# A change to a kernel

A Trainium2 kernel in raw Bass. Each change is traced through the code before it is run; then its result is given, and at the end why.

## The inputs

From the reference program:

~~~python
D_MODEL = 1024
BATCH = 1
SEQ = 512
DEPTH = 1
MEM_LEN = 256
ROPE_THETA = 10000.0
RMS_EPS = 1e-6
Q_BLOCK = 128
MLA_HEADS = 8
MLA_NOPE = 64
MLA_ROPE = 32
MLA_V = 64
MLA_Q_RANK = 256
MLA_KV_RANK = 128
SWA_HEADS = 8
SWA_KV_HEADS = 2
SWA_HEAD_DIM = 64
SWA_WINDOW = 128
XA_HEADS = 4
XA_HEAD_DIM = 128
N_EXPERTS = 32
TOP_K = 4
D_EXPERT = 1024
SWIGLU_ALPHA = 1.702
SWIGLU_LIMIT = 7.0
MOE_BLOCK = 128
N_BRANCHES = 3
COL_MLA_Q = MLA_Q_RANK
COL_MLA_KV = MLA_KV_RANK
COL_MLA_KR = MLA_ROPE
COL_SWA_Q = SWA_HEADS * SWA_HEAD_DIM
COL_SWA_K = SWA_KV_HEADS * SWA_HEAD_DIM
COL_SWA_V = SWA_KV_HEADS * SWA_HEAD_DIM
COL_XA_Q = XA_HEADS * XA_HEAD_DIM
COL_GATES = N_BRANCHES * D_MODEL
D_IN_PROJ = COL_MLA_Q + COL_MLA_KV + COL_MLA_KR + COL_SWA_Q + COL_SWA_K + COL_SWA_V + COL_XA_Q + COL_GATES
kernel_name = "hybrid_mla_swa_xattn_moe_layer"
_drawn_inputs = setup_inputs
def setup_inputs(seed: int = 0) -> dict:
    key = jax.random.key(seed)
    ks = jax.random.split(key, 32)
    f32 = jnp.float32
    def w(k, shape, fan_in):
        return jax.random.normal(k, shape, f32) * (fan_in ** -0.5)
    def gain(k, shape):
        return 1.0 + 0.05 * jax.random.normal(k, shape, f32)
    def bias(k, shape):
        return 0.01 * jax.random.normal(k, shape, f32)
    L = DEPTH
    return {
        "x": jax.random.normal(ks[0], (BATCH, SEQ, D_MODEL), f32),
        "mem": jax.random.normal(ks[1], (BATCH, MEM_LEN, D_MODEL), f32),
        "positions": jnp.broadcast_to(jnp.arange(SEQ, dtype=jnp.int32), (BATCH, SEQ)),
        "g_mix": gain(ks[2], (L, D_MODEL)),
        "w_in": w(ks[3], (L, D_MODEL, D_IN_PROJ), D_MODEL),
        "g_mla_q": gain(ks[4], (L, MLA_Q_RANK)),
        "w_mla_uq": w(ks[5], (L, MLA_Q_RANK, MLA_HEADS * (MLA_NOPE + MLA_ROPE)), MLA_Q_RANK),
        "g_mla_kv": gain(ks[6], (L, MLA_KV_RANK)),
        "w_mla_ukv": w(ks[7], (L, MLA_KV_RANK, MLA_HEADS * (MLA_NOPE + MLA_V)), MLA_KV_RANK),
        "w_mla_o": w(ks[8], (L, MLA_HEADS * MLA_V, D_MODEL), MLA_HEADS * MLA_V),
        "swa_sinks": 0.5 * jax.random.normal(ks[9], (L, SWA_HEADS), f32),
        "w_swa_o": w(ks[10], (L, SWA_HEADS * SWA_HEAD_DIM, D_MODEL), SWA_HEADS * SWA_HEAD_DIM),
        "g_mem": gain(ks[11], (L, D_MODEL)),
        "w_mem_kv": w(ks[12], (L, D_MODEL, 2 * XA_HEADS * XA_HEAD_DIM), D_MODEL),
        "w_xa_o": w(ks[13], (L, XA_HEADS * XA_HEAD_DIM, D_MODEL), XA_HEADS * XA_HEAD_DIM),
        "b_gate": bias(ks[14], (L, COL_GATES)),
        "w_out": w(ks[15], (L, D_MODEL, D_MODEL), D_MODEL),
        "g_ffn": gain(ks[16], (L, D_MODEL)),
        "w_router": w(ks[17], (L, D_MODEL, N_EXPERTS), D_MODEL),
        "b_router": bias(ks[18], (L, N_EXPERTS)),
        "w_gate_up": w(ks[19], (L, N_EXPERTS, D_MODEL, 2 * D_EXPERT), D_MODEL),
        "b_gate_up": bias(ks[20], (L, N_EXPERTS, 2 * D_EXPERT)),
        "w_down": w(ks[21], (L, N_EXPERTS, D_EXPERT, D_MODEL), D_EXPERT),
        "b_down": bias(ks[22], (L, N_EXPERTS, D_MODEL)),
        "g_final": gain(ks[23], (D_MODEL,)),
    }
def setup_inputs(seed=0):
    import zlib
    import numpy as np
    out = dict(_drawn_inputs(seed))
    spreads = {}
    factors = {'swa_sinks': 6.118, 'b_gate': 18.985, 'b_gate_up': 8.0, 'b_down': 8.0, 'g_mla_q': 3.635}
    for name, (base, spread) in spreads.items():
        noise = np.random.default_rng([zlib.crc32(name.encode()), seed]).standard_normal(out[name].shape)
        drawn = base * np.exp(spread * noise) if base else spread * noise
        out[name] = __import__('jax').numpy.asarray(drawn.astype(out[name].dtype))
    for name, factor in factors.items():
        out[name] = (out[name] * factor).astype(out[name].dtype)
    return out
~~~

## The kernel

This version passes the check below. Parts that the changes do not touch are left out, as marked.

~~~python
from contextlib import ExitStack
import numpy as np
import concourse.bass as bass
from concourse import mybir
P = 128
ALU = mybir.AluOpType
ACT = mybir.ActivationFunctionType
AX = mybir.AxisListType
F32 = mybir.dt.float32
F32R = mybir.dt.float32r
BF16 = mybir.dt.bfloat16
I32 = mybir.dt.int32
U32 = mybir.dt.uint32
D = 1024
# ... lines 15 to 18 left out
KT = D // P
# ... lines 20 to 27 left out
NE, TOPK, DE = 32, 4, 1024
ALPHA, LIMIT = 1.702, 7.0
HALF = DE // 2
# ... lines 31 to 42 left out
PI_SAFE = 3.1415925
NOWHERE = float(2 ** 22)
# ... lines 45 to 50 stand in the diff
    def panel(name, weight, col, n, kt, per, outs):
        ids = []
        for k0 in range(0, kt, per):
            ids.append(len(chunks))
            chunks.append((name, weight, col, n, k0, per))
        panels[name] = dict(ids=ids, per=per, n=n, outs=outs)
# ... lines 57 to 125 left out
def build_layer(nc, x, mem, positions, g_mix, w_in, g_mla_q, w_mla_uq, g_mla_kv, w_mla_ukv, w_mla_o,
# ... lines 127 to 131 left out
    NF = len(chunks)
    U = len(units)
    owner = []
# ... lines 135 to 150 left out
    with ExitStack() as ctx:
# ... lines 152 to 154 left out
        def at(name, shape, dt, kb, extra=0):
            size = int(np.prod(shape[1:])) * (2 if dt == BF16 else 4)
# ... lines 157 to 164 stand in the diff
        xT_lo = at("xT_lo", [P, KT, SEQ], F32R, 88)
        mT_hi = at("mT_hi", [P, KT, SEQ], F32R, 72)
        mT_lo = at("mT_lo", [P, KT, SEQ], F32R, 88)
        rows = at("rows", [P, M + T, D], F32, 104)
        junkf = at("junkf", [P, D], F32, 140)
        junk = at("junk", [P, D], F32, 128)
# ... lines 171 to 210 left out
        ident = at("ident", [P, P], F32, 196)
# ... lines 212 to 237 left out
        inv_f = at("inv_f", [P, 48], F32, 135)
        exT_hi = at("exT_hi", [P, 2, KT, P], F32R, 96)
# ... lines 240 to 254 stand in the diff
        picks = at("picks", [P, T, P], F32, 168)
        wr = at("wr", [P, KT, NE], F32, 170)
# ... lines 257 to 288 left out
        PA = [ctx.enter_context(nc.psum_tensor(f"PA{i}", [P, 512], F32)) for i in range(4)]
        SC = [ctx.enter_context(nc.psum_tensor(f"SC{i}", [P, 512], F32)) for i in range(2)]
        PTb = ctx.enter_context(nc.psum_tensor("PTb", [P, 512], F32))
        OB = ctx.enter_context(nc.psum_tensor("OB", [P, 512], F32))
        def sem(name):
            return ctx.enter_context(nc.semaphore(name))
        consts = sem("consts")
        rows_in = [sem(f"rows_in{i}") for i in range(M + T)]
        gmem_in, gmix_in, pos_in, bg_in = (sem(n) for n in ("gmem_in", "gmix_in", "pos_in", "bg_in"))
        gq_in, gkv_in = sem("gq_in"), sem("gkv_in")
        raw_in = [sem(f"raw_in{i}") for i in range(RING)]
        moe_in = [sem(f"moe_in{i}") for i in range(RAW)]
        hi_ready, lo_ready, used = sem("hi_ready"), sem("lo_ready"), sem("used")
        ticket_done = sem("ticket_done")
        free_v, free_a = sem("free_v"), sem("free_a")
        part_hi = sem("part_hi")
        sq_done, var_done, root_done = sem("sq_done"), sem("var_done"), sem("root_done")
        normed = sem("normed")
        sel_ready, bg_hi, bg_ready = sem("sel_ready"), sem("bg_hi"), sem("bg_ready")
        trig, trig_ready = sem("trig"), sem("trig_ready")
        row_ready = sem("row_ready")
# ... lines 310 to 316 stand in the diff
        hs_ready, hs_stored = sem("hs_ready"), sem("hs_stored")
        mask_ready, over_ready, gd_ready = sem("mask_ready"), sem("over_ready"), sem("gd_ready")
        sub_done, gexp_done = sem("sub_done"), sem("gexp_done")
        bb_hi, bb_ready = sem("bb_hi"), sem("bb_ready")
        route_ready, list_ready, gt_ready = sem("route_ready"), sem("list_ready"), sem("gt_ready")
        xg_clear = sem("xg_clear")
        pick_ready, pick_summed, tok_ready = sem("pick_ready"), sem("pick_summed"), sem("tok_ready")
        shift_ready, rank_copied = sem("shift_ready"), sem("rank_copied")
        xg_in, xt_turned, xt_hi, xt_ready = sem("xg_in"), sem("xt_turned"), sem("xt_hi"), sem("xt_ready")
        gu_done, g_ready, sig_ready, hid_ready = sem("gu_done"), sem("g_ready"), sem("sig_ready"), sem("hid_ready")
        ht_turned, ht_hi, ht_ready = sem("ht_turned"), sem("ht_hi"), sem("ht_ready")
        y_ready, y_stored = sem("y_ready"), sem("y_stored")
        pool_awake = sem("pool_awake")
        yk_in = [sem(f"yk_in{t}") for t in range(T)]
# ... lines 331 to 337 stand in the diff
                return (qt + 1) * P, QK ** -0.5
# ... lines 339 to 341 left out
        def freed(n):
            who = owner[n]
            return (free_v if who == "v" else free_a), sum(1 for w in owner[:n + 1] if w == who)
        def final_chunk(c):
            return c == panels[chunks[c][0]]["ids"][-1]
        def used_up(c):
            if final_chunk(c):
# ... lines 349 to 368 stand in the diff
            if n >= 4:
                eng.wait_ge(*freed(n - 4))
            return PA[n % 4]
        def bank(key):
            return PA[ticket_of[key] % 4]
        block = ctx.enter_context(nc.Block())
        @block.sync
        def _(sp):
            def rows_load(i):
                src = mem[0, i * P:(i + 1) * P, :] if i < M else x[0, (i - M) * P:(i - M + 1) * P, :]
                sp.dma_start(rows[:, i, :], src).then_inc(rows_in[i], 16)
            def chunk_load(c):
                name, w, col, n, k0, per = chunks[c]
                src = weights[w][0, k0 * P:(k0 + per) * P, col:col + n].rearrange("(k p) n -> p k n", p=P)
                dst = raw[:, c % RING, 0:per * n].rearrange("p (k n) -> p k n", k=per)
                if c >= RING:
                    sp.wait_ge(lo_ready, c - RING + 1)
# ... lines 386 to 395 left out
            sp.dma_start(gmix_b[:, :], g_mix[0:1, :].to_broadcast([P, D])).then_inc(gmix_in, 16)
            chunk_load(2)
            sp.dma_start(pos_i[:, :], positions[0].rearrange("(t p) -> p t", p=P), allow_slow_non_contiguous=True).then_inc(pos_in, 16)
            sp.wait_ge(consts, NCONST)
# ... lines 400 to 402 left out
            sp.dma_start(gq_b[:, :], g_mla_q[0:1, :].to_broadcast([P, QR])).then_inc(gq_in, 16)
            sp.dma_start(gkv_b[:, :], g_mla_kv[0:1, :].to_broadcast([P, KVR])).then_inc(gkv_in, 16)
            for c in range(RING, panels["O21"]["ids"][0] + 1):
                chunk_load(c)
            sp.wait_ge(*used_up(panels["O20"]["ids"][0]))
            sp.dma_start(h[:, :, :], x[0].rearrange("(t p) d -> p t d", p=P)).then_inc(h_in, 16)
            chunk_load(panels["W0"]["ids"][0])
            sp.dma_start(gffn_b[:, :], g_ffn[0:1, :].to_broadcast([P, D])).then_inc(late_in, 16)
            sp.dma_start(wr[:, :, :], w_router[0].rearrange("(k p) e -> p k e", p=P)).then_inc(late_in, 16)
            sp.dma_start(br_b[:, :], b_router[0:1, :].to_broadcast([P, NE])).then_inc(late_in, 16)
# ... lines 413 to 419 stand in the diff
            def expert_load(e, cc, slot):
                dst = raw_moe[slot][:, :]
                if cc < 8:
                    hf, k0 = cc // 4, (cc % 4) * 2
                    for k in range(2):
                        src = w_gate_up[0, bass.ds(e, 1), (k0 + k) * P:(k0 + k + 1) * P, :] \
                            .rearrange("o p (s f n) -> (o p) s f n", s=2, f=2)[:, :, hf, :]
                        sp.dma_start(dst[:, k * 1024:(k + 1) * 1024].rearrange("p (s n) -> p s n", s=2),
                                     src).then_inc(moe_in[slot], 16)
                else:
# ... lines 430 to 452 stand in the diff
                with sp.If(j < n_over):
                    e = sp.value_load(over_ei[0:1, bass.ds(j, 1)], min_val=0, max_val=NE - 1)
# ... lines 455 to 460 stand in the diff
                             .rearrange("(p k) d -> p k d", k=TOPK)).then_inc(yk_in[t], 16)
            for t in range(T):
                sp.wait_ge(fin_ready, t + 1)
                sp.dma_start(out[0, t * P:(t + 1) * P, :], fin[:, t, :]).then_inc(out_done, 16)
            sp.wait_ge(out_done, 16 * T)
        @block.gpsimd
        def _(pool):
            def done(ins):
                ins.then_inc(consts, 1)
            pool.dma_start(sink_b[:, :], swa_sinks[0:1, :].to_broadcast([P, SWA_H])).then_inc(y_stored, 16)
# ... lines 471 to 473 left out
            pool.memset(ident[:, :], 0.0).then_inc(consts, 1)
# ... lines 475 to 538 left out
            def body(e, par, ahead):
                if ahead >= 1:
                    gather((par + 1) % 2, e + 1)
                if ahead >= 2:
                    pick_expert(bass.ds(e + 2, 1), e + 2)
                scatter(par, e)
# ... lines 545 to 549 left out
            pool.wait_ge(list_ready, 1)
            n_over = pool.value_load(over_n[0:1, 0:1], min_val=0, max_val=MAX_OVER)
# ... lines 552 to 559 left out
        def _(act):
            def split(c):
                per, n = chunks[c][5], chunks[c][3]
# ... lines 563 to 569 stand in the diff
                    act.wait_ge(sq_done, squares[0])
# ... lines 571 to 573 left out
            def angles():
# ... lines 575 to 579 left out
                act.activation(bg[:, :], bg_raw[:, :], ACT.Copy).then_inc(bg_hi, 1)
            roots = 0
            for s in steps:
# ... lines 583 to 612 left out
                elif s[0] == "mm":
                    _, name, ci, oi = s
# ... lines 615 to 621 left out
                    elif last and name == "UKV":
                        t, half = oi // 2, oi % 2
# ... lines 624 to 637 left out
                elif s[0] == "S":
# ... lines 639 to 648 left out
                    n, scale = unit_size(units[u])
# ... lines 650 to 657 left out
                elif s[0] == "turn_h":
                    t = s[1]
                    act.wait_ge(h_turned, 2 * t + 1)
                    act.activation(hgT[:, 0:4, t * P:(t + 1) * P],
                                   PTb[:, :].rearrange("p (k n) -> p k n", n=P), ACT.Copy).then_inc(hT_copied_a, 1)
                elif s[0] == "T":
# ... lines 664 to 668 left out
                    act.activation(probsT[:, u % 2, 0:n], PTb[:, 0:n], ACT.Copy).then_inc(pt_done, 1)
# ... lines 670 to 674 left out
            for t in range(T):
                act.activation(hs[:, t, :], hs[:, t, :], ACT.Copy, scale=stat[:, 16 + t:17 + t]).then_inc(hs_ready, 1)
            for t in range(T):
                act.wait_ge(hs_ready, t + 1)
# ... lines 679 to 699 stand in the diff
                               OB[:, :].rearrange("p (k n) -> p k n", n=P), ACT.Copy).then_inc(ht_hi, 1)
            def x_hi(par, r, n):
# ... lines 702 to 747 stand in the diff
                    act.wait_ge(fsq, t)
# ... lines 749 to 752 left out
        def _(pe):
            def product(ps, parts, w_hi, w_lo, first, last):
                pe.matmul(ps, parts[0], w_hi, start=first, stop=False)
                pe.matmul(ps, parts[0], w_lo, start=False, stop=False)
                return pe.matmul(ps, parts[1], w_hi, start=False, stop=last)
            def lhs_of(name, oi, k):
                t = panels[name]["outs"][oi][0]
                cols = slice(t * P, (t + 1) * P)
                if name in ("MK", "MV"):
                    return memT_hi[:, k, cols], memT_lo[:, k, cols]
                if name == "UQ":
                    return cT_hi[:, k, cols], cT_lo[:, k, cols]
                if name == "UKV":
                    return cT_hi[:, 2, cols], cT_lo[:, 2, cols]
                if name[0] == "O":
                    return attT_hi[:, k, cols], attT_lo[:, k, cols]
                if name[0] == "W":
                    return mT_hi[:, k, cols], mT_lo[:, k, cols]
                return xT_hi[:, k, cols], xT_lo[:, k, cols]
# ... lines 772 to 784 left out
            def turn(s):
# ... lines 786 to 828 left out
                elif kind == "m":
                    pe.wait_ge(*freed(ticket_of[("out", "O21", T - 1)]))
# ... lines 831 to 833 left out
                last.then_inc(ticket_done, 1)
            def multiply(s):
                _, name, ci, oi = s
                p = panels[name]
                _, col, n = p["outs"][oi]
                c, per = p["ids"][ci], p["per"]
                key = ("out", name, oi)
                first, final = ci == 0, ci == len(p["ids"]) - 1
                ps = (take(pe, key) if first else bank(key))[:, 0:n]
                lhs_ready(name, oi)
                pe.wait_ge(lo_ready, c + 1)
                width = p["n"]
# ... lines 846 to 852 stand in the diff
                if final and bias:
# ... lines 854 to 856 left out
                if final:
                    last.then_inc(ticket_done, 1)
            def scores(u):
# ... lines 860 to 865 left out
                if kind == "mla":
                    pe.wait_ge(*freed(ticket_of[("turn", "km", hh)]))
# ... lines 868 to 891 left out
            def times_v(u):
# ... lines 893 to 897 left out
                for j in range(blocks):
                    kb = j + (qt + 1 - blocks if kind == "swa" else 0)
# ... lines 900 to 948 left out
            last.then_inc(ticket_done, 1)
# ... lines 950 to 952 left out
            last.then_inc(ticket_done, 1)
# ... lines 954 to 959 left out
            def turn_x(r, n):
                pe.wait_ge(xg_in, n * 16 + 16)
                if r:
                    pe.wait_ge(xt_ready, n * 2 + 1)
                for j in range(4):
# ... lines 965 to 982 stand in the diff
                for s_ in range(2):
                    col = s_ * DE + half * HALF
                    last = pe.matmul(PA[2 * half + s_][:, :], sel[:, :], bb[:, col:col + HALF], start=False, stop=True)
                last.then_inc(gu_done, 1)
# ... lines 987 to 1034 stand in the diff
            pe.matmul(ps[:, 0:NE], over[:, :], upto32[:, :], start=True, stop=True).then_inc(ticket_done, 1)
            pe.wait_ge(gd_ready, 1)
            ps = take(pe, "GT")
            for t in range(T):
                last = pe.transpose(ps[0:NE, t * P:(t + 1) * P], gdense[:, t, :], ident[:, :])
            last.then_inc(ticket_done, 1)
            pe.wait_ge(gt_ready, 1)
            for t in range(T):
                for hf in range(2):
                    ps = take(pe, ("bias", t, hf))
                    pe.matmul(ps[:, :], GT[:, t * P:(t + 1) * P], bdn[:, hf * 512:(hf + 1) * 512],
                              start=True, stop=True).then_inc(ticket_done, 1)
                if t % 2:
# ... lines 1048 to 1053 stand in the diff
            body(NE - 2, 0, True)
            body(NE - 1, 1, False)
            pe.wait_ge(list_ready, 1)
            n_over = pe.value_load(over_n[0:1, 0:1], min_val=0, max_val=MAX_OVER)
            with pe.Fori(0, MAX_OVER) as j:
                with pe.If(j < n_over):
                    e = pe.value_load(over_ei[0:1, bass.ds(j, 1)], min_val=0, max_val=NE - 1)
# ... lines 1061 to 1066 stand in the diff
            chain = [0]
            def link(ins):
                chain[0] += 1
                ins.then_inc(dve_chain, 1)
                dve.wait_ge(dve_chain, chain[0])
# ... lines 1072 to 1079 stand in the diff
                A = ropeA[:, 0:n].rearrange("p (h a d) -> p h a d", h=heads, a=2)
                B = ropeB[:, 0:n].rearrange("p (h a d) -> p h a d", h=heads, a=2)
                c = cosv[:, t, freq:freq + half].unsqueeze(1).unsqueeze(1).to_broadcast([P, heads, 2, half])
                s_ = sinv[:, t, freq:freq + half].unsqueeze(1).unsqueeze(1).to_broadcast([P, heads, 2, half])
                link(dve.tensor_tensor(A, s4, c, ALU.mult))
                ins = dve.tensor_tensor(B, s4, s_, ALU.mult)
# ... lines 1086 to 1088 left out
                dve.tensor_tensor(dst1, A[:, :, 0, :], B[:, :, 1, :], ALU.subtract).then_inc(dve_chain, 1)
# ... lines 1090 to 1120 left out
            for s in steps:
# ... lines 1122 to 1197 left out
                elif s[0] == "mm":
                    _, name, ci, oi = s
# ... lines 1200 to 1210 left out
                    if final and name[0] != "G" and name != "UKV":
# ... lines 1212 to 1224 left out
                        elif name == "UQ":
                            half = oi % 2
# ... lines 1227 to 1261 left out
                elif s[0] == "S":
                    u = s[1]
                    kind, hh, _ = units[u]
                    n, scale = unit_size(units[u])
# ... lines 1266 to 1328 left out
            dve.wait_ge(*freed(ticket_of["rank"]))
# ... lines 1330 to 1334 left out
            def find_rows(par, n, blocks_stored):
# ... lines 1336 to 1338 left out
                dve.tensor_scalar(idx_t[:, 0:1], p1, 0.0, NOWHERE, ALU.is_equal, ALU.mult).then_inc(find_chain, 1)
                dve.wait_ge(find_chain, n * 3 - 2)
                dve.scalar_tensor_tensor(idx_t[:, 1:2], p1, -1.0, idx_t[:, 0:1], ALU.add, ALU.add).then_inc(find_chain, 1)
                dve.wait_ge(find_chain, n * 3 - 1)
                dve.tensor_copy(asg_sb[:, par:par + 1], idx_t[:, 1:2]).then_inc(find_chain, 1)
# ... lines 1344 to 1356 stand in the diff
            link(dve.scalar_tensor_tensor(over[:, :], cnt, float(2 * P), over[:, :], ALU.is_gt, ALU.add))
            ins = dve.scalar_tensor_tensor(over[:, :], cnt, float(3 * P), over[:, :], ALU.is_gt, ALU.add)
# ... lines 1359 to 1362 left out
            link(dve.tensor_scalar(idx_t[:, 0:1], PTb[:, 0:1], 0.0, NOWHERE, ALU.is_equal, ALU.mult))
            link(dve.scalar_tensor_tensor(idx_t[:, 1:2], PTb[:, 0:1], -1.0, idx_t[:, 0:1], ALU.add, ALU.add))
            link(dve.tensor_copy(asg_sb[:, 0:1], idx_t[:, 1:2]))
# ... lines 1366 to 1372 stand in the diff
            link(dve.reciprocal(gsum, gsum))
            link(dve.tensor_tensor(gk[:, :, :], gk[:, :, :], gsum.unsqueeze(2).to_broadcast([P, T, TOPK]), ALU.mult))
            link(dve.tensor_tensor(tmp512[:, :, :, :], onehot[:, :, :, :], over_experts(gk), ALU.mult))
            dve.tensor_reduce(gdense[:, :, :], by_expert(tmp512), AX.X, ALU.add).then_inc(gd_ready, 1)
            dve.wait_ge(ticket_done, ticket_of["ends"] + 1)
# ... lines 1378 to 1380 left out
            dve.wait_ge(ticket_done, ticket_of["GT"] + 1)
# ... lines 1382 to 1385 left out
            def x_lo(par, r, n):
                dve.wait_ge(xt_hi, n * 2 + r + 1)
                a = slice(4 * r, 4 * r + 4)
                dve.tensor_tensor(exT_lo[:, par, a, :], PTb[:, :].rearrange("p (k n) -> p k n", n=P),
# ... lines 1390 to 1404 stand in the diff
                dve.tensor_tensor(hT_lo[:, a, :], OB[:, :].rearrange("p (k n) -> p k n", n=P),
                                  hT_hi[:, a, :].bitcast(F32), ALU.subtract).then_inc(ht_ready, 1)
            def select(n):
                dve.wait_ge(gu_done, n * 2 + 2)
                dve.tensor_scalar(sel[:, :], ecol[:, bass.ds(n, 1)].to_broadcast([64, P]), rowid[:, 0:1], None,
# ... lines 1410 to 1436 stand in the diff
                    dve.wait_ge(ticket_done, ticket_of[key] + 1)
                    m = h[:, t, hf * 512:(hf + 1) * 512]
                    dve.tensor_tensor(m, m, bank(key)[:, :], ALU.add).then_inc(free_v, 1)
                if t % 2:
                    x_lo(0, t // 2, 0)
# ... lines 1442 to 1445 left out
            link(dve.tensor_tensor(past_end, is_past, ends_b, ALU.mult))
# ... lines 1447 to 1449 left out
            link(dve.scalar_tensor_tensor(over_b[:, :], over_b[:, :], -1.0, over_i[:, :, 0], ALU.mult, ALU.add))
            link(dve.tensor_scalar(over_b[:, :], over_b[:, :], 1.0, float(P), ALU.add, ALU.mult))
# ... lines 1452 to 1462 stand in the diff
                    e = dve.value_load(over_ei[0:1, bass.ds(j, 1)], min_val=0, max_val=NE - 1)
                    dve.wait_ge(pick_ready, j + NE)
                    dve.tensor_scalar(rank_o[:, :], rank_e[:, :, bass.ds(e, 1)].rearrange("p t o -> p (t o)"),
                                      over_b[:, bass.ds(j, 1)], None, ALU.subtract).then_inc(shift_ready, 1)
# ... lines 1467 to 1475 stand in the diff
                                  ALU.mult, ALU.add).then_inc(fvar, 1)
                dve.wait_ge(froot, t + 1)
                link(dve.reciprocal(stat[:, 24 + t:25 + t], stat[:, 24 + t:25 + t]))
                dve.scalar_tensor_tensor(fin[:, t, :], h[:, t, :], stat[:, 24 + t:25 + t], gfin_b[:, :],
                                         ALU.mult, ALU.mult).then_inc(fin_ready, 1)
# ... lines 1481 to 1510 left out
~~~

## The check

Each version is built for the chip and then run in the instruction-level simulator with its race detector on. The run must end, and the outputs must be finite and agree with the reference within bounds. A version can fail by a data race, a semaphore race, a deadlock, NaN or inf, wrong values, a read of memory that it has not written, or a refusal by the build. The simulator fills memory that was never written with NaN and refuses most reads of bytes that still belong to an earlier tile.

## Change 1, to the kernel above

~~~diff
--- before.py
+++ after.py
@@ -45,6 +45,7 @@
 MAX_OVER = 16
 CH = 12
 RING = 3
+ERING = 4
 RAW = 8
 def make_plan():
     panels, chunks, steps = {}, [], []
@@ -157,8 +158,8 @@
             off = int(kb * K) + extra
             assert base + off + size <= nc.sbuf_top, (name, off, size)
             return nc.alloc_sbuf_tensor_at(name, shape, dt, offset=base + off)
-        hi = at("w_hi", [P, RING, 2048], F32R, 0)
-        lo = at("w_lo", [P, RING, 2048], F32R, 24)
+        hi = [at(f"w_hi{i}", [P, 2048], F32R, kb) for i, kb in enumerate((0, 8, 16, 152))]
+        lo = [at(f"w_lo{i}", [P, 2048], F32R, kb) for i, kb in enumerate((24, 32, 40, 120))]
         raw = at("w_raw", [P, RING, 2048], F32, 48)
         raw_moe = [at(f"w_raw_moe{i}", [P, 2048], F32, kb) for i, kb in enumerate((48, 56, 64, 72, 80, 88, 160, 188))]
         xT_hi = at("xT_hi", [P, KT, SEQ], F32R, 72)
@@ -240,15 +241,15 @@
         exT_lo = at("exT_lo", [P, 2, KT, P], F32R, 104)
         hT_hi = at("hT_hi", [P, KT, P], F32R, 112)
         hT_lo = at("hT_lo", [P, KT, P], F32R, 116)
-        g_sb = at("g_sb", [P, 2, HALF], F32, 120)
-        u_sb = at("u_sb", [P, 2, HALF], F32, 124)
-        s_sb = at("s_sb", [P, 2, HALF], F32, 128)
-        h_sb = at("h_sb", [P, 2, HALF], F32, 132)
+        g_sb = at("g_sb", [P, HALF], F32, 128)
+        u_sb = at("u_sb", [P, HALF], F32, 130)
+        s_sb = at("s_sb", [P, HALF], F32, 132)
+        h_sb = at("h_sb", [P, HALF], F32, 134)
         xg = at("xg", [P, D], F32, 136)
         y_sb = at("y_sb", [P, D], F32, 140)
         bb = at("bb", [64, 2 * DE], F32R, 144)
         bdn = at("bdn", [NE, D], F32, 152)
-        gfin_b = at("gfin_b", [P, D], F32, 156)
+        gfin_b = at("gfin_b", [P, D], F32, 188)
         gffn_b = at("gffn_b", [P, D], F32, 160)
         onehot = at("onehot", [P, T, TOPK, NE], F32, 164)
         tmp512 = at("tmp512", [P, T, TOPK, NE], F32, 166)
@@ -310,7 +311,7 @@
         row_k = sem("row_k")
         s_done, nm_done, exp_done, es_done = sem("s_done"), sem("nm_done"), sem("exp_done"), sem("es_done")
         t_done, pt_done, av_done, o_done = sem("t_done"), sem("pt_done"), sem("av_done"), sem("o_done")
-        h_in, late_in = sem("h_in"), sem("late_in")
+        h_in, late_in, gfin_in = sem("h_in"), sem("late_in"), sem("gfin_in")
         dve_chain = sem("dve_chain")
         hg_ready, h_turned, hT_copied_a, hT_copied_v = (sem(n) for n in ("hg_ready", "h_turned", "hT_copied_a", "hT_copied_v"))
         logits_done, rms_ready = sem("logits_done"), sem("rms_ready")
@@ -331,7 +332,7 @@
         find_chain, glu_chain = sem("find_chain"), sem("glu_chain")
         h_final, fsq, fvar, froot, fin_ready, out_done = (sem(n) for n in ("h_final", "fsq", "fvar", "froot", "fin_ready", "out_done"))
         NCONST = 12
-        LATE = 7
+        LATE = 6
         def unit_size(unit):
             kind, _, qt = unit
             if kind == "mla":
@@ -349,20 +350,20 @@
                 name = chunks[c][0]
                 return ticket_done, ticket_of[("out", name, len(panels[name]["outs"]) - 1)] + 1
             return used, sum(1 for d in range(c + 1) if not final_chunk(d))
-        def expert_place(i, par):
-            def place(cc):
-                c = par * CH + cc
-                if c >= 2 * CH:
-                    c -= 2 * CH
-                    return c % RAW, i * (2 * CH // RAW) + (2 * CH // RAW + c // RAW + 1)
+        def turn_of(cc, after_another, before_another):
+            if cc == 0 and after_another:
+                return -2
+            return cc + 1 if cc >= CH - 2 and before_another else cc
+        def expert_slot(i, par):
+            def slot(w):
+                c = par * CH + w
                 return c % RAW, i * (2 * CH // RAW) + (c // RAW + 1)
-            return place
-        def further_place(j):
-            def place(cc):
-                rs = cc % RAW
-                per_block = 2 if rs < CH - RAW else 1
-                return rs, j * per_block + (NE * CH // RAW + cc // RAW + 1)
-            return place
+            return slot
+        def further_slot(j):
+            def slot(w):
+                per_block = 2 if w % RAW < CH - RAW else 1
+                return w % RAW, j * per_block + (NE * CH // RAW + w // RAW + 1)
+            return slot
         NU = sum(1 for c in range(NF) if not final_chunk(c))
         def take(eng, key):
             n = ticket_of[key]
@@ -413,7 +414,6 @@
             for part in range(2):
                 sp.dma_start(bb_raw[32 * part:32 * part + 32, :], b_gate_up[0]).then_inc(late_in, 16)
             sp.dma_start(bdn[:, :], b_down[0]).then_inc(late_in, 16)
-            sp.dma_start(gfin_b[:, :], g_final.rearrange("(a d) -> a d", a=1).to_broadcast([P, D])).then_inc(late_in, 16)
             for c in range(panels["W0"]["ids"][0] + 1, NF):
                 chunk_load(c)
             sp.wait_ge(*used_up(NF - 1))
@@ -430,23 +430,30 @@
                     k0 = (cc - 8) * 2
                     src = w_down[0, bass.ds(e, 1), k0 * P:(k0 + 2) * P, :].rearrange("o (k p) n -> (o p) k n", p=P)
                     sp.dma_start(dst.rearrange("p (k n) -> p k n", k=2), src).then_inc(moe_in[slot], 32)
-            for par in range(2):
-                for cc in range(CH):
-                    c = par * CH + cc
-                    if c == 6:
-                        sp.wait_ge(*freed(len(owner) - 1))
-                        sp.wait_ge(list_ready, 1)
-                    elif c == 7:
-                        sp.wait_ge(bb_ready, 1)
-                    elif c >= RAW:
-                        sp.wait_ge(lo_ready, NF + c - RAW + 1)
-                    expert_load(par, cc, c % RAW)
-            with sp.Fori(1, NE // 2) as i:
+            def pair_order(first, last):
+                order = [(0, 0)] if first else []
                 for par in range(2):
-                    for cc in range(CH):
-                        c = par * CH + cc
-                        sp.wait_ge(lo_ready, i * (2 * CH) + (NF + c - RAW + 1))
-                        expert_load(i * 2 + par, cc, c % RAW)
+                    ahead = not (last and par)
+                    order += [(par, cc) for cc in range(1, CH - 2)]
+                    order += [(par + 1, 0)] if ahead else []
+                    order += [(par, CH - 2), (par, CH - 1)]
+                return order
+            for c, (par, cc) in enumerate(pair_order(True, False)):
+                if c == 6:
+                    sp.wait_ge(*freed(len(owner) - 1))
+                    sp.wait_ge(list_ready, 1)
+                elif c == 7:
+                    sp.wait_ge(bb_ready, 1)
+                elif c >= RAW:
+                    sp.wait_ge(lo_ready, NF + c - RAW + 1)
+                expert_load(par, cc, c % RAW)
+            def pair(i, last):
+                for c, (par, cc) in enumerate(pair_order(False, last), 1):
+                    sp.wait_ge(lo_ready, i * (2 * CH) + (NF + c - RAW + 1))
+                    expert_load(i * 2 + par, cc, c % RAW)
+            with sp.Fori(1, NE // 2 - 1) as i:
+                pair(i, False)
+            pair(NE // 2 - 1, True)
             sp.wait_ge(list_ready, 1)
             n_over = sp.value_load(over_n[0:1, 0:1], min_val=0, max_val=MAX_OVER)
             with sp.Fori(0, MAX_OVER) as j:
@@ -455,6 +462,8 @@
                     for cc in range(CH):
                         sp.wait_ge(lo_ready, j * CH + (NF + NE * CH + (cc - RAW + 1 if cc >= RAW else 0)))
                         expert_load(e, cc, cc % RAW)
+            sp.wait_ge(lo_ready, n_over * CH + (NF + NE * CH))
+            sp.dma_start(gfin_b[:, :], g_final.rearrange("(a d) -> a d", a=1).to_broadcast([P, D])).then_inc(gfin_in, 16)
             sp.wait_ge(y_stored, n_over * 16 + 16 * (NE + 1))
             for t in range(T):
                 sp.dma_start(yk[:, t, :, :], y_rows[t * P * TOPK:(t + 1) * P * TOPK, :]
@@ -563,7 +572,7 @@
                 act.wait_ge(raw_in[c % RING], 16 * (c // RING + 1))
                 if c >= RING:
                     act.wait_ge(*used_up(c - RING))
-                act.activation(hi[:, c % RING, 0:per * n], raw[:, c % RING, 0:per * n], ACT.Copy).then_inc(hi_ready, 1)
+                act.activation(hi[c % RING][:, 0:per * n], raw[:, c % RING, 0:per * n], ACT.Copy).then_inc(hi_ready, 1)
             squares = [0]
             def square(src, col):
                 if squares[0]:
@@ -679,21 +688,20 @@
                 act.dma_start(xn_rows[t * P:(t + 1) * P, :], hs[:, t, :]).then_inc(hs_stored, 16)
             act.wait_ge(late_in, 16 * LATE)
             act.activation(bb[:, :], bb_raw[:, :], ACT.Copy).then_inc(bb_hi, 1)
-            def esplit(cc, n, place):
-                slot = (NF + cc) % RING
-                rs, loads = place(cc)
+            def esplit(w, n, place):
+                slot, (rs, loads) = w % ERING, place(w)
                 act.wait_ge(moe_in[rs], loads * 32)
-                act.wait_ge(used, n * CH + (NU + cc - RING + 1))
-                act.activation(hi[:, slot, :], raw_moe[rs][:, :], ACT.Copy).then_inc(hi_ready, 1)
+                act.wait_ge(used, n * CH + (NU + w - ERING + 1))
+                act.activation(hi[slot][:, :], raw_moe[rs][:, :], ACT.Copy).then_inc(hi_ready, 1)
             act.wait_ge(*used_up(NF - 1))
-            esplit(0, 0, expert_place(0, 0))
+            esplit(0, 0, expert_slot(0, 0))
             act.wait_ge(sub_done, 1)
             act.activation(gk[:, :, :], gk[:, :, :], ACT.Exp).then_inc(gexp_done, 1)
-            esplit(1, 0, expert_place(0, 0))
-            esplit(2, 0, expert_place(0, 0))
+            esplit(1, 0, expert_slot(0, 0))
+            esplit(2, 0, expert_slot(0, 0))
             def sigmoid(half, n):
                 act.wait_ge(g_ready, n * 2 + half + 1)
-                act.activation(s_sb[:, half, :], g_sb[:, half, :], ACT.Sigmoid, scale=ALPHA).then_inc(sig_ready, 1)
+                act.activation(s_sb[:, :], g_sb[:, :], ACT.Sigmoid, scale=ALPHA).then_inc(sig_ready, 1)
             def hidden_hi(half, n):
                 act.wait_ge(ht_turned, n * 2 + half + 1)
                 act.activation(hT_hi[:, 4 * half:4 * half + 4, :],
@@ -702,46 +710,52 @@
                 act.wait_ge(xt_turned, n * 2 + r + 1)
                 act.activation(exT_hi[:, par, 4 * r:4 * r + 4, :],
                                PTb[:, :].rearrange("p (k n) -> p k n", n=P), ACT.Copy).then_inc(xt_hi, 1)
-            def y_copy(n):
-                act.wait_ge(used, n * CH + (NU + CH))
+            def y_copy(n, before_another):
+                act.wait_ge(used, n * CH + (NU + turn_of(CH - 1, True, before_another) + 1))
                 act.wait_ge(y_stored, n * 16 + 16)
                 act.activation(y_sb[:, 0:512], SC[0][:, :], ACT.Copy).then_inc(y_ready, 1)
                 act.activation(y_sb[:, 512:1024], SC[1][:, :], ACT.Copy).then_inc(y_ready, 1)
             def body(n, par, ahead, place, place_next=None):
-                for cc in range(RING, 6):
-                    esplit(cc, n, place)
+                esplit(5, n, place)
+                esplit(6, n, place)
                 sigmoid(0, n)
-                for cc in range(6, 9):
-                    esplit(cc, n, place)
+                esplit(7, n, place)
+                esplit(8, n, place)
                 hidden_hi(0, n)
                 esplit(9, n, place)
-                esplit(10, n, place)
-                sigmoid(1, n)
                 if ahead:
                     x_hi(1 - par, 0, n + 1)
+                esplit(10, n, place)
+                if ahead:
+                    x_hi(1 - par, 1, n + 1)
+                sigmoid(1, n)
                 esplit(11, n, place)
+                if ahead:
+                    esplit(12, n, place)
                 hidden_hi(1, n)
                 if ahead:
-                    x_hi(1 - par, 1, n + 1)
-                    for cc in range(RING):
-                        esplit(cc, n + 1, place_next)
-                y_copy(n)
+                    for w in range(1, 5):
+                        esplit(w, n + 1, place_next)
+                y_copy(n, ahead)
             x_hi(0, 0, 0)
             x_hi(0, 1, 0)
+            act.wait_ge(ticket_done, len(owner))
+            esplit(3, 0, expert_slot(0, 0))
+            esplit(4, 0, expert_slot(0, 0))
             with act.Fori(0, NE // 2 - 1) as i:
                 for par in range(2):
-                    body(i * 2 + par, par, True, expert_place(i, par), expert_place(i, par + 1))
-            body(NE - 2, 0, True, expert_place(NE // 2 - 1, 0), expert_place(NE // 2 - 1, 1))
-            body(NE - 1, 1, False, expert_place(NE // 2 - 1, 1))
+                    body(i * 2 + par, par, True, expert_slot(i, par), expert_slot(i, par + 1))
+            body(NE - 2, 0, True, expert_slot(NE // 2 - 1, 0), expert_slot(NE // 2 - 1, 1))
+            body(NE - 1, 1, False, expert_slot(NE // 2 - 1, 1))
             act.wait_ge(list_ready, 1)
             n_over = act.value_load(over_n[0:1, 0:1], min_val=0, max_val=MAX_OVER)
             with act.Fori(0, MAX_OVER) as j:
                 with act.If(j < n_over):
                     x_hi(0, 0, j + NE)
                     x_hi(0, 1, j + NE)
-                    for cc in range(RING):
-                        esplit(cc, j + NE, further_place(j))
-                    body(j + NE, 0, False, further_place(j))
+                    for w in range(5):
+                        esplit(w, j + NE, further_slot(j))
+                    body(j + NE, 0, False, further_slot(j))
             for t in range(T):
                 act.wait_ge(h_final, t + 1)
                 if t:
@@ -846,7 +860,7 @@
                 bias = name[0] == "G"
                 for k in range(per):
                     w = slice(k * width + col, k * width + col + n)
-                    last = product(ps, lhs_of(name, oi, ci * per + k), hi[:, c % RING, w], lo[:, c % RING, w],
+                    last = product(ps, lhs_of(name, oi, ci * per + k), hi[c % RING][:, w], lo[c % RING][:, w],
                                    first and k == 0, final and k == per - 1 and not bias)
                 if oi == len(p["outs"]) - 1 and not final:
                     last.then_inc(used, 1)
@@ -965,18 +979,19 @@
                     k = 4 * r + j
                     last = pe.transpose(PTb[:, j * P:(j + 1) * P], xg[:, k * P:(k + 1) * P], ident[:, :])
                 last.then_inc(xt_turned, 1)
-            def gate_up(cc, n, par):
-                slot, half = (NF + cc) % RING, cc // 4
-                pe.wait_ge(lo_ready, n * CH + (NF + cc + 1))
+            def gate_up(cc, n, par, after_another=True):
+                w_ = turn_of(cc, after_another, True)
+                slot, half = w_ % ERING, cc // 4
+                pe.wait_ge(lo_ready, n * CH + (NF + w_ + 1))
                 for kk in range(2):
                     k = (cc % 4) * 2 + kk
                     x_h, x_l = exT_hi[:, par, k, :], exT_lo[:, par, k, :]
                     w = [slice(kk * 1024 + s_ * 512, kk * 1024 + (s_ + 1) * 512) for s_ in range(2)]
                     for part, first in ((hi, k == 0), (lo, False)):
                         for s_ in range(2):
-                            pe.matmul(PA[2 * half + s_][:, :], x_h, part[:, slot, w[s_]], start=first, stop=False)
+                            pe.matmul(PA[2 * half + s_][:, :], x_h, part[slot][:, w[s_]], start=first, stop=False)
                     for s_ in range(2):
-                        last = pe.matmul(PA[2 * half + s_][:, :], x_l, hi[:, slot, w[s_]], start=False, stop=False)
+                        last = pe.matmul(PA[2 * half + s_][:, :], x_l, hi[slot][:, w[s_]], start=False, stop=False)
                 last.then_inc(used, 1)
             def biases(half, n):
                 pe.wait_ge(sel_ready, n + 7)
@@ -987,48 +1002,51 @@
             def turn_hidden(half, n):
                 pe.wait_ge(hid_ready, n * 2 + half + 1)
                 for j in range(4):
-                    last = pe.transpose(OB[:, j * P:(j + 1) * P], h_sb[:, half, j * P:(j + 1) * P], ident[:, :])
+                    last = pe.transpose(OB[:, j * P:(j + 1) * P], h_sb[:, j * P:(j + 1) * P], ident[:, :])
                 last.then_inc(ht_turned, 1)
-            def down(cc, n):
-                slot = (NF + cc) % RING
+            def down(cc, n, before_another):
+                w_ = turn_of(cc, True, before_another)
+                slot = w_ % ERING
                 if cc == 8:
                     pe.wait_ge(ht_ready, n * 2 + 1)
                     pe.wait_ge(y_ready, n * 2 + 2)
                 if cc == 10:
                     pe.wait_ge(ht_ready, n * 2 + 2)
-                pe.wait_ge(lo_ready, n * CH + (NF + cc + 1))
+                pe.wait_ge(lo_ready, n * CH + (NF + w_ + 1))
                 for kk in range(2):
                     k = (cc - 8) * 2 + kk
                     w = [slice(kk * 1024 + s_ * 512, kk * 1024 + (s_ + 1) * 512) for s_ in range(2)]
                     for part, first in ((hi, k == 0), (lo, False)):
                         for s_ in range(2):
-                            pe.matmul(SC[s_][:, :], hT_hi[:, k, :], part[:, slot, w[s_]], start=first, stop=False)
+                            pe.matmul(SC[s_][:, :], hT_hi[:, k, :], part[slot][:, w[s_]], start=first, stop=False)
                     for s_ in range(2):
-                        last = pe.matmul(SC[s_][:, :], hT_lo[:, k, :], hi[:, slot, w[s_]], start=False, stop=(k == KT - 1))
+                        last = pe.matmul(SC[s_][:, :], hT_lo[:, k, :], hi[slot][:, w[s_]], start=False, stop=(k == KT - 1))
                 last.then_inc(used, 1)
             def body(n, par, ahead):
-                pe.wait_ge(xt_ready, n * 2 + 2)
-                gate_up(0, n, par)
+                gate_up(1, n, par)
                 if ahead:
                     pick_sum(bass.ds(n + 1, 1), n + 1)
-                for cc in range(1, 4):
-                    gate_up(cc, n, par)
+                gate_up(2, n, par)
+                gate_up(3, n, par)
                 biases(0, n)
                 gate_up(4, n, par)
                 gate_up(5, n, par)
                 turn_hidden(0, n)
                 gate_up(6, n, par)
+                if ahead:
+                    turn_x(0, n + 1)
                 gate_up(7, n, par)
                 biases(1, n)
                 if ahead:
-                    turn_x(0, n + 1)
-                down(8, n)
-                down(9, n)
+                    turn_x(1, n + 1)
+                down(8, n, ahead)
+                down(9, n, ahead)
                 turn_hidden(1, n)
                 if ahead:
-                    turn_x(1, n + 1)
-                down(10, n)
-                down(11, n)
+                    pe.wait_ge(xt_ready, n * 2 + 4)
+                    gate_up(0, n + 1, 1 - par)
+                down(10, n, ahead)
+                down(11, n, ahead)
             pick_sum(slice(0, 1), 0)
             pe.wait_ge(over_ready, 1)
             ps = take(pe, "ends")
@@ -1048,6 +1066,8 @@
                     turn_x(t // 2, 0)
             pe.wait_ge(bb_ready, 1)
             pe.wait_ge(*freed(len(owner) - 1))
+            pe.wait_ge(xt_ready, 2)
+            gate_up(0, 0, 0, False)
             with pe.Fori(0, NE // 2 - 1) as i:
                 for par in range(2):
                     body(i * 2 + par, par, True)
@@ -1061,6 +1081,8 @@
                     pick_sum(bass.ds(e, 1), j + NE)
                     turn_x(0, j + NE)
                     turn_x(1, j + NE)
+                    pe.wait_ge(xt_ready, j * 2 + (NE * 2 + 2))
+                    gate_up(0, j + NE, 0, False)
                     body(j + NE, 0, False)
         @block.vector
         def _(dve):
@@ -1072,8 +1094,8 @@
             def split(c):
                 per, n = chunks[c][5], chunks[c][3]
                 dve.wait_ge(hi_ready, c + 1)
-                dve.tensor_tensor(lo[:, c % RING, 0:per * n], raw[:, c % RING, 0:per * n],
-                                  hi[:, c % RING, 0:per * n].bitcast(F32), ALU.subtract).then_inc(lo_ready, 1)
+                dve.tensor_tensor(lo[c % RING][:, 0:per * n], raw[:, c % RING, 0:per * n],
+                                  hi[c % RING][:, 0:per * n].bitcast(F32), ALU.subtract).then_inc(lo_ready, 1)
             def rope(src, heads, half, freq, t, dst1, dst2, free, ready):
                 s4 = src.rearrange("p h (a d) -> p h a d", a=2)
                 n = heads * 2 * half
@@ -1344,13 +1366,12 @@
                 dve.wait_ge(find_chain, n * 3)
                 dve.tensor_scalar(tok_sb[:, par:par + 1], asg_sb[:, par:par + 1], 2, None,
                                   ALU.logical_shift_right).then_inc(tok_ready, 1)
-            def esplit(cc, n, place):
-                slot = (NF + cc) % RING
-                dve.wait_ge(hi_ready, n * CH + (NF + cc + 1))
-                rs = place(cc)[0]
-                dve.tensor_tensor(lo[:, slot, :], raw_moe[rs][:, :], hi[:, slot, :].bitcast(F32),
+            def esplit(w, n, place):
+                slot, rs = w % ERING, place(w)[0]
+                dve.wait_ge(hi_ready, n * CH + (NF + w + 1))
+                dve.tensor_tensor(lo[slot][:, :], raw_moe[rs][:, :], hi[slot][:, :].bitcast(F32),
                                   ALU.subtract).then_inc(lo_ready, 1)
-            esplit(0, 0, expert_place(0, 0))
+            esplit(0, 0, expert_slot(0, 0))
             dve.wait_ge(ticket_done, ticket_of["count"] + 1)
             cnt = bank("count")[0:NE, 0:P]
             link(dve.tensor_scalar(over[:, :], cnt, float(P), None, ALU.is_gt))
@@ -1366,7 +1387,7 @@
             dve.tensor_scalar(tok_sb[:, 0:1], asg_sb[:, 0:1], 2, None, ALU.logical_shift_right).then_inc(tok_ready, 1)
             dve.wait_ge(bb_hi, 1)
             dve.tensor_tensor(bb[32:64, :], bb_raw[32:64, :], bb[32:64, :].bitcast(F32), ALU.subtract).then_inc(bb_ready, 1)
-            esplit(1, 0, expert_place(0, 0))
+            esplit(1, 0, expert_slot(0, 0))
             dve.wait_ge(gexp_done, 1)
             gsum = mx[:, 0:T]
             link(dve.reduce_sum(gsum, gk[:, :, :], AX.X))
@@ -1390,15 +1411,15 @@
                                   exT_hi[:, par, a, :].bitcast(F32), ALU.subtract).then_inc(xt_ready, 1)
             def swiglu(half, n):
                 dve.wait_ge(gu_done, n * 2 + half + 3)
-                dve.tensor_scalar(g_sb[:, half, :], PA[2 * half][:, :], LIMIT, None, ALU.min).then_inc(g_ready, 1)
-                dve.tensor_scalar(u_sb[:, half, :], PA[2 * half + 1][:, :], LIMIT, -LIMIT, ALU.min, ALU.max).then_inc(glu_chain, 1)
+                dve.tensor_scalar(g_sb[:, :], PA[2 * half][:, :], LIMIT, None, ALU.min).then_inc(g_ready, 1)
+                dve.tensor_scalar(u_sb[:, :], PA[2 * half + 1][:, :], LIMIT, -LIMIT, ALU.min, ALU.max).then_inc(glu_chain, 1)
                 dve.wait_ge(glu_chain, n * 4 + (2 * half + 1))
                 dve.wait_ge(g_ready, n * 2 + half + 1)
-                dve.scalar_tensor_tensor(u_sb[:, half, :], u_sb[:, half, :], 1.0, g_sb[:, half, :],
+                dve.scalar_tensor_tensor(u_sb[:, :], u_sb[:, :], 1.0, g_sb[:, :],
                                          ALU.add, ALU.mult).then_inc(glu_chain, 1)
                 dve.wait_ge(glu_chain, n * 4 + (2 * half + 2))
                 dve.wait_ge(sig_ready, n * 2 + half + 1)
-                dve.tensor_tensor(h_sb[:, half, :], u_sb[:, half, :], s_sb[:, half, :], ALU.mult).then_inc(hid_ready, 1)
+                dve.tensor_tensor(h_sb[:, :], u_sb[:, :], s_sb[:, :], ALU.mult).then_inc(hid_ready, 1)
             def hidden_lo(half, n):
                 dve.wait_ge(ht_hi, n * 2 + half + 1)
                 a = slice(4 * half, 4 * half + 4)
@@ -1410,27 +1431,29 @@
                                   ALU.is_equal).then_inc(sel_ready, 1)
             def body(n, par, ahead, place, place_next=None):
                 select(n)
-                esplit(3, n, place)
-                esplit(4, n, place)
+                esplit(5, n, place)
                 if ahead:
                     find_rows(1 - par, n + 1, n)
-                esplit(5, n, place)
+                esplit(6, n, place)
                 swiglu(0, n)
-                for cc in range(6, 9):
-                    esplit(cc, n, place)
+                esplit(7, n, place)
+                esplit(8, n, place)
                 hidden_lo(0, n)
                 esplit(9, n, place)
-                swiglu(1, n)
+                if ahead:
+                    x_lo(1 - par, 0, n + 1)
                 esplit(10, n, place)
                 if ahead:
-                    x_lo(1 - par, 0, n + 1)
+                    x_lo(1 - par, 1, n + 1)
+                swiglu(1, n)
                 esplit(11, n, place)
+                if ahead:
+                    esplit(12, n, place)
                 hidden_lo(1, n)
                 if ahead:
-                    x_lo(1 - par, 1, n + 1)
-                    for cc in range(RING):
-                        esplit(cc, n + 1, place_next)
-            esplit(2, 0, expert_place(0, 0))
+                    for w in range(1, 5):
+                        esplit(w, n + 1, place_next)
+            esplit(2, 0, expert_slot(0, 0))
             for t in range(T):
                 for hf in range(2):
                     key = ("bias", t, hf)
@@ -1452,11 +1475,13 @@
             link(dve.tensor_copy(over_ei[:, :], over_e[:, :]))
             link(dve.tensor_copy(ecol[:, NE:], over_e[0:64, :]))
             dve.tensor_copy(over_n[:, :], ends[0:1, NE - 1:NE]).then_inc(list_ready, 1)
+            esplit(3, 0, expert_slot(0, 0))
+            esplit(4, 0, expert_slot(0, 0))
             with dve.Fori(0, NE // 2 - 1) as i:
                 for par in range(2):
-                    body(i * 2 + par, par, True, expert_place(i, par), expert_place(i, par + 1))
-            body(NE - 2, 0, True, expert_place(NE // 2 - 1, 0), expert_place(NE // 2 - 1, 1))
-            body(NE - 1, 1, False, expert_place(NE // 2 - 1, 1))
+                    body(i * 2 + par, par, True, expert_slot(i, par), expert_slot(i, par + 1))
+            body(NE - 2, 0, True, expert_slot(NE // 2 - 1, 0), expert_slot(NE // 2 - 1, 1))
+            body(NE - 1, 1, False, expert_slot(NE // 2 - 1, 1))
             n_over = dve.value_load(over_n[0:1, 0:1], min_val=0, max_val=MAX_OVER)
             with dve.Fori(0, MAX_OVER) as j:
                 with dve.If(j < n_over):
@@ -1467,9 +1492,10 @@
                     find_rows(0, j + NE, j + NE)
                     x_lo(0, 0, j + NE)
                     x_lo(0, 1, j + NE)
-                    for cc in range(RING):
-                        esplit(cc, j + NE, further_place(j))
-                    body(j + NE, 0, False, further_place(j))
+                    for w in range(5):
+                        esplit(w, j + NE, further_slot(j))
+                    body(j + NE, 0, False, further_slot(j))
+            dve.wait_ge(gfin_in, 16)
             def finish(t):
                 dve.wait_ge(fsq, t + 1)
                 dve.tensor_scalar(stat[:, 24 + t:25 + t], stat[:, 20 + t:21 + t], 1.0 / D, EPS,
~~~

### Trace

1. Hunks in order.
 - ERING=4. `hi`/`lo` become lists with fourth slots at 152 and 120 KiB.
 - `g_sb`, `u_sb`, `s_sb`, `h_sb` lose the half index and sit at 128, 130, 132, 134. `gfin_b` moves 156 to 188.
 - New semaphore `gfin_in`; LATE 7 to 6.
 - `turn_of`, `expert_slot`, `further_slot` replace the place functions.
 - SP: gfin load leaves the late group, expert loads follow `pair_order`, gfin loads after all splits.
 - ACT: chunk split indexing, `esplit` on four slots, `y_copy`, new body order.
 - PE: `gate_up(0)` of the next expert moves between `turn_hidden(1)` and `down(10)`; both `turn_x` move earlier.
 - DVE: matching splits, single-buffered swiglu, `gfin_in` wait.

2. Space. The 2048-float slots are 8 KiB each. `lo[3]` is 120–128, after `hT_lo` (116–120) and before `g_sb` (128–130). `u`, `s`, `h` end at 136, where `xg` begins. `hi[3]` is 152–160, between `bb` (144–152) and `raw_moe[6]` (160–168). It covers `bdn` (152–156) and the vacated `gfin_b`. `gfin_b` 188–192 covers half of `raw_moe[7]`. Of the overlaps named here, two live ones need ordering: bdn/hi[3] and gfin_b/raw_moe[7].

3. Is `bdn` still being read when hi[3] is first written? The chunk phase uses only `c % RING`, so slots 0–2. The first slot 3 write is `esplit(3, 0, ...)`, after `act.wait_ge(ticket_done, len(owner))`. Every ticket increments once on PE and the bias matmuls are the printed last ones, so all bdn reads are done. bdn is written under `late_in`, on which ACT waited 16*6. The remaining late DMAs are gffn, wr, br, two bb_raw, bdn: six.

4. lo[3] replaces bytes formerly of g_sb/u_sb, and is now written earlier. Earlier tenants are partly in left-out lines. Of the printed ones, `rows` covers 104–128 and belongs to the input norms. DVE's write needs hi_ready NF+4, hence ACT past `x_hi(0,1,0)` and all PE tickets. That is behind the whole attention and router stage and the first gather.

5. Does the piece numbering agree everywhere? PE issue order is 0, then per expert 1..9, next 0, 10, 11. `turn_of(0)` gives -2 for expert n+1, i.e. piece 10 of n; 10 gives 11 and 11 gives 12. Piece 12 of n is piece 0 of n+1, and 12%4=0, so slots agree; -2%4=2 equals 10%4. The last expert has `before_another` False: 10 and 11 stay. Total 1 + 31*12 + 11 = 384 = NE*CH.

6. SP loads. `pair_order(True, False)` has 25 entries, c=0..24, slot c%8. It gives (0,0),(0,1)..(0,9),(1,0),(0,10),(0,11),(1,1)...(2,0),(1,10),(1,11). At c=10 this is expert 1 chunk 0, matching piece 10. For i=1, c=1: slot 1, wait NF+24+1-7=NF+18; the previous load in slot 1 was piece 17, whose split makes lo_ready NF+18. The last pair, i=15, has 23 entries, c=1..23.
 Counts on moe_in: `expert_slot(0,1)` at w=12 gives c=24, slot 0, load 4; `expert_slot(1,0)` at w=0 would give 3+1=4. Last: c=23, slot 7, load 45+3=48; further blocks start at 48+1. One slot never has two loads in flight, because each reload waits for the split of the earlier piece, so the shared semaphore of two 16s is safe.

7. Slot reuse of hi/lo. `esplit(w)` waits used NU+n*12+w-3, the completion of piece w-4. At n=0, w=0..2 the bound is below NU, but `used_up(NF - 1)` was waited on and PE finishes matmuls in program order. w=3: fresh slot. w=4 needs NU+1, `gate_up(0,0)`. DVE writes lo after hi_ready, so it inherits the order.

8. Startup deadlock? ACT at `esplit(4,0)` needs gate_up(0,0), which needs bb_ready, the last freed, xt_ready 2 and lo_ready NF+1. DVE gives these before or without `esplit(4)`: x_lo runs inside the bias loop, piece 0 is split early. SP's c=6 waits for list_ready, which DVE emits before `esplit(3)`, and pieces 0..5 load before it. No cycle.

9. Middle trip, n with ahead.
 - DVE `select`, 5, find_rows(n+1), 6, swiglu(0); ACT 5, 6, sigmoid(0). Piece 5 needs gate_up(1), 6 needs gate_up(2). find_rows needs pick_sum(n+1), issued just after gate_up(1).
 - biases(0) needs pieces up to 3 and `select`: available. Pieces 7, 8 need gate_up(3), (4); hidden_hi(0) needs turn_hidden(0) after gate_up(5), whose piece is ready.
 - Piece 9 needs gate_up(5). PE then does gate_up(6) and `turn_x(0,n+1)`, waiting for the gather fed by find_rows.
 - ACT x_hi(0), then piece 10 needing gate_up(6); PE gate_up(7), biases(1), turn_x(1) waiting for x_lo(0). DVE reaches x_lo(0) after piece 9.
 - x_hi(1)/x_lo(1), swiglu(1)/sigmoid(1); piece 11 needs gate_up(7), 12 needs down(8).
 - down(8) wants y_ready from `y_copy(n-1)`, already issued earlier on ACT. down(9), turn_hidden(1), then gate_up(0,n+1) with xt_ready 2n+4 and lo_ready n*12+NF+11, both produced before ACT's hidden_hi(1).
 - Next pieces 1..4 need down(9), gate_up(0), down(10), down(11); down(10) needs hidden_lo(1) and piece 11, both earlier on DVE. `y_copy(n)` waits n*12+NU+13, exactly down(11).
 Nothing waits on a later item of its own queue. Pool's gather and scatter lines are partly left out.

10. Single-buffered swiglu. Can DVE overwrite g_sb while ACT reads it? Half 0's last multiply waits sig_ready, so ACT is done. ACT's second s_sb write follows hidden_hi(0), which waits ht_turned, itself after hid_ready from DVE's read of s_sb. DVE's second u_sb and h_sb writes follow hidden_lo(0), which waits ht_hi, after PE turned h_sb. Across experts hidden_lo(1,n) plays the same part.

11. PSUM. The PSUM page of the Trainium skill makes simultaneous access to one bank and quadrant an error.
 - gate_up(0,n+1) restarts PA[0], PA[1]; swiglu(0,n) finished reading before hid_ready, on which turn_hidden(0) waited. DVE then reads PA[2], PA[3], separate banks.
 - PTb: turn_x(0,n+1) follows the gather and so find_rows; turn_x(1) waits x_lo(0); a later write, such as pick_sum(n+2) if it uses PTb, comes after xt_ready 2n+4.
 - OB: turn_hidden(1) follows down(8), which waited ht_ready 2n+1.
 The earlier turns write exT[1-par], whose reader gate_up(7,n-1) precedes turn_x on PE.

12. Tail. Further blocks use pieces 0..11: PE waits xt_ready 2(j+32)+2 and piece 0, ACT and DVE split 0..4 and then the body, so pieces 4 and on wait on gate_up(0) normally. gfin's DMA waits lo_ready n_over*12+NF+384, the last split, after which raw_moe[7] has no reader. DVE waits `gfin_in` 16 before `finish`. The final tenants yk and fin have left-out addresses; a 64 KiB or 16 KiB tensor cannot start at 188 below ident at 196, though one ending past 188 is not excluded by print.

13. Weighing. No certain fault was met. The riskiest new access is ACT's write of hi[3] over bdn, closed by `act.wait_ge(ticket_done, len(owner))`. The remaining doubt is placements and Pool waits in left-out lines, with a race as the likeliest failure. The forecast is a pass.

Verdict before the run: it passes the check (chance of passing: 85 in 100).

### Result

The version passed the check.

## Why change 1 passed

A near version read memory that it had not written, or went out of bounds:

~~~text
RuntimeError: Attempt to read data for sbuf tensor bdn_151 (id: 108) accessed memory that's potentially conflicting with
  - w_hi3_52 (line 160, 
~~~

From that version to this one:

~~~diff
--- before.py
+++ after.py
@@ -690,5 +690,5 @@
             act.activation(bb[:, :], bb_raw[:, :], ACT.Copy).then_inc(bb_hi, 1)
             def esplit(w, n, place):
-                slot, (rs, loads) = (NF + w) % ERING, place(w)
+                slot, (rs, loads) = w % ERING, place(w)
                 act.wait_ge(moe_in[rs], loads * 32)
                 act.wait_ge(used, n * CH + (NU + w - ERING + 1))
@@ -982,5 +982,5 @@
             def gate_up(cc, n, par, after_another=True):
                 w_ = turn_of(cc, after_another, True)
-                slot, half = (NF + w_) % ERING, cc // 4
+                slot, half = w_ % ERING, cc // 4
                 pe.wait_ge(lo_ready, n * CH + (NF + w_ + 1))
                 for kk in range(2):
@@ -1007,5 +1007,5 @@
             def down(cc, n, before_another):
                 w_ = turn_of(cc, True, before_another)
-                slot = (NF + w_) % ERING
+                slot = w_ % ERING
                 if cc == 8:
                     pe.wait_ge(ht_ready, n * 2 + 1)
@@ -1368,5 +1368,5 @@
                                   ALU.logical_shift_right).then_inc(tok_ready, 1)
             def esplit(w, n, place):
-                slot, rs = (NF + w) % ERING, place(w)[0]
+                slot, rs = w % ERING, place(w)[0]
                 dve.wait_ge(hi_ready, n * CH + (NF + w + 1))
                 dve.tensor_tensor(lo[slot][:, :], raw_moe[rs][:, :], hi[slot][:, :].bitcast(F32),
~~~

The break was likeliest in the new fourth slot: `w_hi3` at 152 KiB, 8 KiB long, covers all of `bdn` (152–156), which the bias matmuls still read while ACT already splits the first expert.

Before those reads ACT may run `esplit(0, 0, ...)`, `esplit(1, 0, ...)` and `esplit(2, 0, ...)`. With `w % ERING` they go to slots 0, 1 and 2. Piece 3 is the first in slot 3, and it stands behind `act.wait_ge(ticket_done, len(owner))`, which follows the bias matmuls' increments.

The near version used `(NF + w) % ERING` on ACT, PE and DVE alike. The message names `bdn` read against `w_hi3`. NF is not printed, but if it were a multiple of 4 the two versions would pick the same slots and could not end differently. So it is not a multiple of 4, and one of pieces 0 to 2 landed in slot 3 ahead of the wait (the message does not say which). PE and DVE must use the same formula to find the slot ACT filled.

The deciding rule comes from the code's addresses and the message: bytes under a live tensor may be rewritten only after its last reader. In the kernel before the change, `hi` had three slots at 0–24 KiB, so no split touched `bdn`.

The trace in hindsight. Step 3 decided it: it takes `esplit(3, 0, ...)` as the first slot 3 write and closes it with the `ticket_done` wait; step 13 ranks the same access as riskiest. Recounts agree: 25 and 23 loads, NF+18, 384 pieces, NF+11, NU+13, six late DMAs. Steps 4, 9, 11 and 12 leaned partly on left-out lines (earlier tenants, Pool's gather and scatter, `pick_sum`, the places of `yk` and `fin`); the pass settles those doubts for the simulator on this input, not for the chip.

To carry over. When a ring gains a slot placed over a still-live tensor, work out which pieces the index formula sends to that slot, and check that the first of them stands behind a wait on the tensor's last reader.
